# A change to a kernel

A Trainium2 kernel in raw Bass. Each change is traced through the code before it is run; then its result is given, and at the end why.

## The inputs

From the reference program:

~~~python
D_MODEL = 1024
BATCH = 1
SEQ = 256
DEPTH = 2
CHUNK = 64
EPS = 1e-6
N_A = DEPTH // 2
N_B = DEPTH - N_A
A_CHUNK = 128
A_DFF = 2 * D_MODEL
A_GROUPS = 8
A_GROUP_DIM = A_DFF // A_GROUPS
B_HEADS = 16
B_HEAD_DIM = D_MODEL // B_HEADS
N_LEFT_CHUNKS = 8
BAND = (N_LEFT_CHUNKS + 1) * CHUNK
MAX_REL = 256
ATTN_SCALE = B_HEAD_DIM ** -0.5
NEG_INF = -1e30
FFN_HIDDEN = -(-8 * D_MODEL // (3 * 256)) * 256
DEPTH_2 = 1
MEM_LEN = 256
HEAD_DIM = 64
NSA_HEADS = 8
NSA_KV_HEADS = 2
NSA_GROUP = NSA_HEADS // NSA_KV_HEADS
SB_HEADS = 8
MIX_WIDTH = (NSA_HEADS + SB_HEADS) * HEAD_DIM
CMP_LEN = 32
CMP_STRIDE = 16
CMP_HIDDEN = 256
SEL_BLOCK = 64
SEL_TOPK = 16
WINDOW = 512
Q_BLOCK = 128
ROT_DIM = HEAD_DIM // 4
ROPE_THETA = 500000.0
MEM_HEADS = 4
D_FF = 2816
NORM_EPS = 1e-6
NEG = -1e30
FORCE_SCORE = 1e4
KV_W = NSA_KV_HEADS * HEAD_DIM
IN_COLS = sum(IN_SPLITS)
_drawn_inputs = setup_inputs
def setup_inputs(seed=0):
    out = dict(first_inputs(seed))
    for name, value in second_inputs(seed + 1).items():
        if name != "x":
            out[name + "_2"] = value
    return out
def setup_inputs(seed=0):
    import zlib
    import numpy as np
    out = dict(_drawn_inputs(seed))
    spreads = {}
    factors = {'a_sgu_norm': 5.47,
     'kv_norm': 8.0,
     'b_norm': 8.0,
     'b_rel_bias': 5.303,
     'ffn_norm': 2.988,
     'nsa_q_norm_2': 8.0,
     'nsa_kc_norm_2': 8.0,
     'nsa_ks_norm_2': 8.0,
     'nsa_kw_norm_2': 8.0,
     'cmp_pos_k_2': 8.0,
     'cmp_pos_v_2': 3.128,
     'mem_x_norm_2': 8.0,
     'mem_kv_norm_2': 8.0,
     'mem_q_norm_2': 8.0,
     'mem_k_norm_2': 8.0,
     'ffn2_norm_2': 3.257}
    for name, (base, spread) in spreads.items():
        noise = np.random.default_rng([zlib.crc32(name.encode()), seed]).standard_normal(out[name].shape)
        drawn = base * np.exp(spread * noise) if base else spread * noise
        out[name] = __import__('jax').numpy.asarray(drawn.astype(out[name].dtype))
    for name, factor in factors.items():
        out[name] = (out[name] * factor).astype(out[name].dtype)
    return out
~~~

## The kernel

This version passes the check below. Parts that the changes do not touch are left out, as marked.

~~~python
from collections import deque
from contextlib import ExitStack
import concourse.bass as bass
import numpy as np
from concourse import mybir
ACT = mybir.ActivationFunctionType
ALU = mybir.AluOpType
AX = mybir.AxisListType
F32 = mybir.dt.float32
F32R = mybir.dt.float32r
I32 = mybir.dt.int32
D = 1024
EPS = 1e-6
# ... lines 14 to 28 left out
    def put(self, eng, fn, after=(), signal=True):
# ... lines 30 to 35 left out
    def pe(self, fn, after=(), signal=False):
        return self.put("pe", fn, after, signal)
    def act(self, fn, after=()):
        return self.put("act", fn, after)
    def dve(self, fn, after=()):
        return self.put("dve", fn, after)
    def pool(self, fn, after=()):
        before = [(self.sem["pool"], self.n["pool"], "pool")] if self.n["pool"] else []
        return self.put("pool", fn, [*after, *before])
    def dma(self, fn, sem, value, after=()):
        self.q["sp"].append((tuple(after), fn, sem, 16))
        return (sem, value, sem.name)
    def now(self):
        return [(self.sem[e], n, e) for e, n in self.n.items() if n]
    def run(self, eng, e):
        seen = {}
        for after, fn, sem, inc in self.q[eng]:
# ... lines 53 to 61 left out
class Weights:
    def __init__(self, Q, raw, raw_sem, half_sem, slots, units):
        self.Q, self.raw, self.raw_sem, self.half_sem, self.units = Q, raw, raw_sem, half_sem, units
# ... lines 65 to 69 left out
        self.ready = deque()
# ... lines 71 to 100 left out
        for _ in range(n):
            if self.begin():
                self.end()
    def begin(self):
        i = self.n_split
        f = self.slot() if i < self.limit else None
        if not f:
            return False
        self.free.remove(f)
        self.n_split += 1
        cols = self.units[i][1]
        raw = self.raw_of(i)
        (hi, lo), last_use = f
        t_hi = self.Q.act(lambda e: e.activation(hi[:, 0:cols], raw, ACT.Copy), [self.loaded[i], *last_use])
        self.begun.append((i, f, t_hi))
        return True
    def end(self):
        if not self.begun:
            return
        i, f, t_hi = self.begun.popleft()
        cols = self.units[i][1]
        raw = self.raw_of(i)
        (hi, lo), last_use = f
        t_lo = self.Q.dve(
            lambda e: e.tensor_tensor(lo[:, 0:cols], raw, hi[:, 0:cols].bitcast(F32), ALU.subtract),
            [self.loaded[i], *last_use, t_hi],
        )
        n, half = self.place[i]
        self.raw_read[n % NRAW] += [t_hi, t_lo]
        self.ready.append((hi, lo, (t_hi, t_lo), f[0], cols))
        if i >= HALVES or half:
            self.load()
# ... lines 133 to 140 left out
    def give(self, slot, last_use):
        self.extra = slot
        self.free.append((slot, tuple(last_use)))
# ... lines 144 to 150 left out
def block(nc, io, out, upto=99):
    ctx = ExitStack()
    sem = lambda name: ctx.enter_context(nc.semaphore(name))
    Q = Queues(sem)
    base = 16512
    K = 1024
# ... lines 157 to 159 left out
    slots, slot_at = [], []
# ... lines 161 to 168 left out
    xT = (at("xThi", [128, 8, 256], F32R, off), at("xTlo", [128, 8, 256], F32R, off + 8 * K))
# ... lines 170 to 183 left out
    PS = [ctx.enter_context(nc.psum_tensor(f"ps{i}", [128, 512], F32)) for i in range(8)]
    ps_free = [()] * 8
    junk_free, tmp_free, xT_free = [], [[], []], [[], []]
    GB, XB, DB = (0, 1), (2, 3), ((4, 5), (6, 7))
    n_stat = [0]
    def stat(n=1):
        n_stat[0] += n
        assert n_stat[0] <= 608
        return stats[:, n_stat[0] - n:n_stat[0]]
# ... lines 193 to 198 left out
    mhalf = stat()
    t_mhalf = Q.pool(lambda e: e.memset(mhalf, -0.5))
    def load(dst, src, name, after=()):
# ... lines 202 to 207 left out
    t_x = [[load_x(0, 0)], []]
# ... lines 209 to 245 left out
    W = Weights(Q, raw, [sem(f"raw{i}") for i in range(NRAW)], [sem(f"raw_half{i}") for i in range(HALVES // 2)], slots[:5], units)
    for _ in range(HALVES):
        W.load()
    t_x[1] = [load_x(1, h) for h in range(2)]
    for _ in range(NRAW - HALVES // 2):
        W.load()
    def mm(ps, w, m, start, stop, after=(), signal=False):
        return Q.pe(lambda e: e.matmul(ps, w, m, start=start, stop=stop), after, signal)
    def three(ps, a, b, start, stop, after=(), signal=False):
# ... lines 255 to 257 left out
    def transposes(bank, srcs, after):
        tok = None
        for i, s in enumerate(srcs):
            tok = Q.pe(
                lambda e, i=i, s=s: e.transpose(PS[bank][:, 128 * i:128 * i + 128], s, ident[:, :]),
                [t_ident, *after, *ps_free[bank]] if i == 0 else (), i == len(srcs) - 1,
            )
        return tok
# ... lines 266 to 270 left out
        ss = stat()
# ... lines 272 to 274 left out
    def rms(t):
        ss, t_ss = square_sum(x[t][:, :], D, t_x[t])
        return rsqrt_mean(ss, D, [t_ss])
    def turn_half(a, h, bank, after):
        return transposes(bank, [a[:, 128 * (4 * h + i):128 * (4 * h + i) + 128] for i in range(4)], after)
    def turn(a, banks, after):
        return [turn_half(a, h, banks[h], [after[h]]) for h in range(2)]
    def turn_x(t, banks):
        return turn(x[t], banks, t_x[t])
    def scaled_half(t, h, bank, t_t, g, t_g, parts, free):
        hi, lo = (a[:, 4 * h:4 * h + 4, 128 * t:128 * t + 128] for a in parts)
        t_m = Q.dve(
            lambda e: e.tensor_tensor(
                tmp[h][:, :, :], PS[bank][:, :].rearrange("p (k n) -> p k n", k=4),
                g[:, 4 * h:4 * h + 4].unsqueeze(2).to_broadcast([128, 4, 128]), ALU.mult),
            [t_t, t_g, *tmp_free[h]],
        )
        ps_free[bank] = [t_m]
        yield
        t_hi = Q.act(lambda e: e.activation(hi, tmp[h][:, :, :], ACT.Copy), [t_m, *free])
        yield
        t_lo = Q.dve(lambda e: e.tensor_tensor(lo, tmp[h][:, :, :], hi.bitcast(F32), ALU.subtract), [t_m, t_hi, *free])
        tmp_free[h] = [t_lo]
        return [t_hi, t_lo]
    def scaled_steps(t, banks, t_t, g, t_g, parts, free):
        halves = [scaled_half(t, h, banks[h], t_t[h], g, t_g, parts, free) for h in range(2)]
        for s in halves:
            next(s)
        ready = []
# ... lines 304 to 309 left out
    def scaled_xT(*args):
        return now(scaled_steps(*args))
    def residual_half(t, h, t_d, bank, factor):
        xs = x[t][:, 512 * h:512 * h + 512]
        ps = PS[bank][:, :]
        if factor == 1.0:
            tok = Q.dve(lambda e: e.tensor_tensor(xs, ps, xs, ALU.add), [t_d, t_x[t][h]])
        else:
            tok = Q.dve(lambda e: e.scalar_tensor_tensor(out=xs, in0=ps, scalar=factor, in1=xs, op0=ALU.mult, op1=ALU.add), [t_d, t_x[t][h]])
        ps_free[bank] = [tok]
        t_x[t][h] = tok
    def residual(t, t_d, banks, factor):
        for h in range(2):
            residual_half(t, h, t_d[h], banks[h], factor)
    def project(bank, parts, ready, pair, cols=512, kts=range(8), last=False):
# ... lines 325 to 352 left out
    def project_steps(bank, parts, ready, pair, cols=512, n=2):
# ... lines 354 to 358 left out
    def now(steps):
        while True:
            try:
                next(steps)
            except StopIteration as stop:
                return stop.value
    def ahead(steps, n):
        for _ in range(n):
            next(steps, None)
# ... lines 368 to 379 left out
        def __init__(self, t_d0, tail, banks, factor, spare=DB[0], long=False):
# ... lines 381 to 383 left out
    def enter(end, wants, first, norm=norm_of):
        banks = XB, end.spare
        ready, r = [[], []], [None, None]
# ... lines 387 to 389 left out
        else:
            t_d = end.tail(0)
        t_t = [turn_x(0, banks[0]), None]
        ready[0].append(scaled_xT(0, banks[0], t_t[0], *wants(0)))
        if end.long:
            t_d = now(end.tail)
# ... lines 396 to 403 left out
        t_d = t_d + end.tail(1)
# ... lines 405 to 407 left out
        t_t[1] = turn_x(1, banks[1])
# ... lines 409 to 420 left out
    def rms_rows(rb, rb8, r, t_r, done, banks):
# ... lines 422 to 425 left out
        t_t = [transposes(banks[t], [junk[:, 128 * t:128 * t + 128]], [t_b[t]]) for t in range(2)]
        junk_free[:] = [t_t[1]]
        yield
        toks = []
# ... lines 430 to 435 left out
    def gmlp():
# ... lines 437 to 463 left out
        def spatial_weights(t):
            r, t_r = rsqrt_mean(ssv[t][0], 2048, [ssv[t][1]])
            hi, lo = (flat(a) for a in wsp[t])
            t_m = Q.dve(lambda e: e.tensor_scalar(junk[:, :], flat(ws), r, None, op0=ALU.mult), [t_r, t_ws, *junk_free])
# ... lines 468 to 475 left out
        t_t = turn_x(0, XB)
        warm(6)
        steps = scaled_steps(0, XB, t_t, gain(0), t_gain, xT, [])
# ... lines 479 to 484 left out
        ready = now(steps)
        W.end()
        pr = [(*rms(0), ready)]
# ... lines 488 to 490 left out
        t_t = turn_x(1, DB[0])
        pair += [W.take(), W.take()]
        t_p0 = [project(GB[0], half_of(xT, 0), ready, pair, 512, range(4, 8))]
        ready = scaled_xT(1, DB[0], t_t, gain(0), t_gain, xT, [])
        pr.append((*rms(1), ready))
        t_p0.append(project(GB[1], half_of(xT, 1), ready, pair, last=True))
        W.begin()
        for c in range(4):
# ... lines 499 to 505 left out
            for t in range(2):
                r, t_r, ready = pr[t]
# ... lines 508 to 511 left out
                t_g = Q.act(lambda e, g=g, r=r, bank=bank: e.activation(g, PS[bank][:, :], ACT.Gelu, scale=r), [t_p, t_r, *ub_free[t]])
# ... lines 513 to 517 left out
                ss, t_ss = square_sum(g, 512, [t_g])
                t_lo = Q.dve(lambda e, hi=hi, lo=lo, g=g: e.tensor_tensor(lo, g, hi.bitcast(F32), ALU.subtract), [t_g, t_hi])
                ub_free[t] = [t_lo, t_ss]
                if c:
                    s2 = stat()
                    t_ss = Q.pool(lambda e, a=ssv[t][0], ss=ss, s2=s2: e.tensor_tensor(s2, a, ss, ALU.add), [t_ss, ssv[t][1]])
                    ss = s2
# ... lines 525 to 536 left out
        def u_project(c, t, pair, t_gs):
            r, t_r, ready = pr[t]
# ... lines 539 to 547 left out
            t_m = Q.dve(lambda e: e.tensor_tensor(m, PS[sp_bank][:, :], gs[c % 2][:, :], ALU.mult), [t_sp, t_gs, *tmp_free[t]])
# ... lines 549 to 561 left out
        uv, t_d = [None, None], [None, None]
# ... lines 563 to 589 left out
        t_d0 = down(DB[0], uvT[0], t_uvT[0], dn, range(4), False, True)
        def tail(h):
            if h:
                W.end()
            tok = down_bank(h, DB[1][h], uvT[1], t_uvT[1], dn, range(4), False, True)
            if h:
                drop(dn, tok)
            return [tok]
        return End(t_d0, tail, DB, 1.0)
    def ffn(k, end, done, wants, factor, norm=norm_of, hook=None):
# ... lines 600 to 604 left out
        t_hT, t_hid, t_d = [None, None], [None, None], [None, None]
        def gated(t, t_p, r, t_r):
            bank = GB[t]
            t_s = Q.act(lambda e: e.activation(sil[t][:, :], PS[bank][:, 0:256], ACT.Silu, scale=r), [t_p, t_r, *sil_free[t]])
# ... lines 609 to 619 left out
        def first(half, r, t_r, ready):
# ... lines 621 to 624 left out
        pr, _, _ = enter(end, wants, first, norm)
# ... lines 626 to 653 left out
        t_d0 = down(DB[0], hT[0], t_hT[0], dn, range(2), False, True)
        def tail(h):
            tok = down_bank(h, DB[1][h], hT[1], t_hT[1], dn, range(2), False, True)
            if h:
                drop(dn, tok)
            return [tok]
        return End(t_d0, tail, DB, factor)
    def attention(end, done, done_own):
# ... lines 662 to 665 left out
        sb = [at(f"a_s{i}", [128, 384], F32, o + 1536 * i) for i in range(4)]
# ... lines 667 to 674 left out
        V = [at(f"a_v{t}", [128, D], F32, o + 4 * K * t) for t in range(2)]
# ... lines 676 to 678 left out
        bias = [at(f"a_b{i}", [128, 4, 256], F32, o + 4 * K * i) for i in range(2)]
# ... lines 680 to 685 left out
        def load_bias(g):
            b = bias[g % 2]
            src = bass.AP(tensor=io["rel"].tensor, offset=513 * 4 * g + 129, ap=[[1, 128], [513, 4], [1, 256]])
            t = Q.dma(lambda e: e.dma_start(b[:, :, :], src), sem_b[g % 2], 16 * (g // 2 + 1), [*done, *bias_free[g % 2]])
# ... lines 690 to 692 left out
        def keep_v(g, t, t_p):
            bank = GB[t]
            t_e = Q.act(lambda e: e.activation(V[t][:, 512 * g:512 * g + 512], PS[bank][:, :], ACT.Copy, scale=pr[t][0]), [t_p, pr[t][1], *done])
# ... lines 696 to 699 left out
        def project_kq(g, what, pair, bank):
            dst, free, parts, scale = (kT, kT_free, xT, rb) if what == "k" else (qT, qT_free, qx, rb8)
# ... lines 702 to 704 left out
            t_e = Q.dve(lambda e: e.tensor_tensor(d[:, :, :], PS[bank][:, :].rearrange("p (a b) -> p a b", a=2),
# ... lines 706 to 712 left out
        def scores(g):
            b = bias[g % 2]
            cols = ((slice(0, 256), slice(0, 256)), (slice(256, 384), slice(0, 128)))
            t_n, t_e = {}, {}
            t_pn[g] = []
            nm, sm, rc = stat(8), stat(8), stat(8)
            W.begin()
            for i in range(0, 4, 2):
                mx = stat(4)
# ... lines 722 to 744 left out
            for i in range(0, 4, 2):
                t_c = Q.dve(lambda e, i=i: e.reciprocal(rc[:, 2 * i:2 * i + 4], sm[:, 2 * i:2 * i + 4]), [t_e[i]])
# ... lines 747 to 752 left out
        t_o = {}
        def mix(g, fill):
            t_pt = {}
            def turn(j):
                bank = XB[j % 2]
                t_t = transposes(bank, [sb[j][:, 128 * i:128 * i + 128] for i in range(3)], [t_pn[g][j]])
                sb_free[j] = [t_t]
                d = PT[j % 2]
                put = (lambda e: e.activation(flat(d), PS[bank][:, 0:384], ACT.Copy)) if j % 2 else (
                    lambda e: e.tensor_copy(flat(d), PS[bank][:, 0:384]))
                t_pt[j] = (Q.act if j % 2 else Q.dve)(put, [t_t, *PT_free[j % 2]])
                ps_free[bank] = [t_pt[j]]
            def pv(h):
                p = PT[h % 2]
                v = [V[t][:, 256 * g + 64 * h:256 * g + 64 * h + 64] for t in range(2)]
                ps = PS[O_bank][64 * (h % 2):64 * (h % 2) + 64, 256 * (h // 2):256 * (h // 2) + 256]
                mm(ps[:, 0:128], v[0], p[:, 2, :], True, True, [t_pt[h], t_V[0][g // 2], t_V[1][g // 2], *(ps_free[O_bank] if h == 0 else ())])
                mm(ps[:, 128:256], v[0], p[:, 0, :], True, False)
                tok = mm(ps[:, 128:256], v[1], p[:, 1, :], False, True, (), True)
                PT_free[h % 2] = [tok]
                return tok
            turn(0)
            turn(1)
            fill(1)
            pv(0)
            turn(2)
            pv(1)
            turn(3)
            fill(1)
            pv(2)
            tok = pv(3)
            t_o[g] = split_evac(PS[O_bank][:, :], [a[:, 2 * g:2 * g + 2, :].rearrange("p a b -> p (a b)") for a in oT], [tok], done)
            ps_free[O_bank] = t_o[g]
# ... lines 786 to 788 left out
        def first(half, r, t_r, ready):
# ... lines 790 to 792 left out
        pr, banks, t_t = enter(end, with_gain(1), first)
# ... lines 794 to 798 left out
        t_p = project(GB[1], half_of(xT, 1), pr[1][2][0], pair_v)
# ... lines 800 to 814 left out
        t_p = now(project_kq(0, "k", pair_k, 0))
        pair_q = pair_of()
        t_p = now(project_kq(0, "q", pair_q, 1))
        def others():
# ... lines 819 to 834 left out
            for u in range(2):
                for g0, g1 in ((0, 2), (2, 3)):
                    while len(wo) < g1:
                        wo.append(W.take())
                    for h in range(2):
                        for g in range(g0, g1):
                            t = down_bank(h, O_banks[u][h], half_of(oT, u), t_o[g], wo, range(2 * g, 2 * g + 2), g == 0, False)
                            if u and h:
                                W.release(wo[g], t)
                            yield
        wo = []
        O_banks = ((0, 1), (4, 5))
        steps = others()
        fill = lambda n: ahead(steps, n)
        fill(1)
        for g in range(4):
# ... lines 851 to 853 left out
            mix(g, fill)
# ... lines 855 to 859 left out
        W.begin()
        t_d0 = [down_bank(h, O_banks[0][h], half_of(oT, 0), t_o[3], wo, range(6, 8), False, True) for h in range(2)]
        def tail(h):
            tok = down_bank(h, O_banks[1][h], half_of(oT, 1), t_o[3], wo, range(6, 8), False, True)
            if h:
                drop(wo[3:], tok)
            return [tok]
        return End(t_d0, tail, O_banks, 1.0, (6, 7))
    class Own:
        pass
    M = Own()
    def own_memory():
# ... lines 872 to 879 left out
        M.causal = put("causal", [128, 256])
        M.strict = put("strict", [128, 3, 128])
        M.tri = put("tri", [128, 128])
        M.ones = put("ones", [128, 128])
        M.cmask = put("cmask", [128, 2, 2, 30])
        M.iota16 = put("iota16", [128, 15], I32)
        M.pos = put("pos", [128, 3], I32)
        M.posf = put("posf", [128, 3])
        M.freq = put("freq", [128, 8])
        M.ang = put("ang", [128, 3, 2, 8])
        M.cyc = put("cyc", [128, 3, 2, 8])
        M.cs = put("cs", [128, 3, 32])
        M.kmT = put("kmT", [128, 2, 256])
        M.vm = [put(f"vm{t}", [128, 256]) for t in range(2)]
        M.gmk = put("gmk", [128, 64])
        M.gmq = put("gmq", [128, 64])
        M.fixed = o
        M.mem = [put(f"mem{t}", [128, D]) for t in range(2)]
        M.mT = (put("mThi", [128, 8, 256], F32R), put("mTlo", [128, 8, 256], F32R))
        M.kv = [put(f"kv{t}", [128, 256]) for t in range(2)]
        M.gfin = put("gfin", [128, D])
        assert o <= END, (o, END)
    def mixer_constants(done):
        lt = [t_iota]
        M.t_const = [
            Q.pool(lambda e: e.memset(M.causal[:, 0:128], 0.0), done),
            Q.pool(lambda e: e.tensor_scalar(M.causal[:, 128:256], iota_t[:, :], 0.0, NEG, op0=ALU.is_gt, op1=ALU.mult), lt),
            Q.pool(lambda e: e.memset(M.strict[:, 1, :], 0.0)),
            *[Q.pool(lambda e, i=i: e.tensor_scalar(M.strict[:, i, :], iota_t[:, :], 0.0, NEG, op0=ALU.is_le, op1=ALU.mult), lt) for i in (0, 2)],
# ... lines 909 to 913 left out
        for t in range(2):
            for h in range(2):
                M.t_const.append(Q.pool(lambda e, t=t, h=h: e.tensor_scalar(
                    M.cmask[:, t, h, 15 * h:15 * h + 15], M.iota16[:, :], 128.0 * t - 31.0, NEG, op0=ALU.is_gt, op1=ALU.mult)))
        M.t_const = [M.t_const[-1]]
        t_p = Q.pool(lambda e: e.memset(M.pos[:, 2:3], 0))
        p = io["positions"]
        s = sem("ld_pos")
        for t in range(2):
            t_l = Q.dma(lambda e, t=t: e.dma_start(M.pos[:, t:t + 1], p[128 * t:128 * t + 128].unsqueeze(1), allow_slow_non_contiguous=True), s, 64, done)
# ... lines 924 to 928 left out
        yield
        t = Q.dve(lambda e: e.tensor_copy(M.posf[:, :], M.pos[:, :]), [t_l, t_p])
        sh = [128, 3, 2, 8]
        t = Q.dve(lambda e: e.tensor_tensor(M.ang[:, :, :, :], M.posf[:, :].unsqueeze(2).unsqueeze(3).to_broadcast(sh),
                                            M.freq[:, :].unsqueeze(1).unsqueeze(1).to_broadcast(sh), ALU.mult), [t, t_f])
        for i in range(2):
            t_c = Q.dve(lambda e, i=i: e.tensor_scalar(M.cyc[:, :, i, :], M.ang[:, :, i, :], 1.0 / (2 * np.pi), 0.25 * i, op0=ALU.mult, op1=ALU.add), [t])
        w, a = (v[:, :, :, :].rearrange("p a b c -> p (a b c)") for v in (M.cyc, M.ang))
        t = Q.dve(lambda e: e.tensor_scalar(w, w, ROUND, None, op0=ALU.add), [t_c])
        t = Q.dve(lambda e: e.tensor_scalar(w, w, -ROUND, None, op0=ALU.add), [t])
        for c in TWO_PI:
            t = Q.dve(lambda e, c=c: e.scalar_tensor_tensor(out=a, in0=w, scalar=-c, in1=a, op0=ALU.mult, op1=ALU.add), [t])
        t = Q.dve(lambda e: e.tensor_scalar(M.ang[:, :, 1, :], M.ang[:, :, 1, :], float(np.float32(np.pi / 2)), None, op0=ALU.add), [t])
        t = Q.dve(lambda e: e.tensor_scalar(a, a, PI, -PI, op0=ALU.min, op1=ALU.max), [t])
        t = Q.act(lambda e: e.activation(a, a, ACT.Sin), [t])
# ... lines 944 to 960 stand in the diff
        w = scratch
        sh = [rows, n, 8]
        t1 = Q.dve(lambda e: e.tensor_tensor(w[:, :, 0:8], a[:, :, 8:16], cs[:, 16:24].unsqueeze(1).to_broadcast(sh), ALU.mult), after)
        t2 = Q.dve(lambda e: e.tensor_tensor(w[:, :, 8:16], a[:, :, 0:8], cs[:, 24:32].unsqueeze(1).to_broadcast(sh), ALU.mult), after)
        t = Q.dve(lambda e: e.tensor_tensor(a[:, :, 0:16], a[:, :, 0:16], cs[:, 0:16].unsqueeze(1).to_broadcast([rows, n, 16]), ALU.mult), [*after, t1, t2])
        return Q.dve(lambda e: e.tensor_tensor(a[:, :, 0:16], a[:, :, 0:16], w, ALU.add), [t])
    def gain_rows(dst, name, after):
# ... lines 968 to 974 stand in the diff
        pr = []
        free_banks = XB[1], GB[0]
        for t in range(2):
            ss, t_ss = square_sum(M.mem[t][:, :], D, [t_l[t]])
            r, t_r = rsqrt_mean(ss, D, [t_ss])
            t_t = turn(M.mem[t], free_banks, [t_l[t], t_l[t]])
            pr.append((r, t_r, scaled_xT(t, free_banks, t_t, gain(8), t_gain, M.mT, done)))
            yield
        pair = [W.take(), W.take()]
        t_n = []
        for t in range(2):
            r, t_r, ready = pr[t]
            bank = GB[t]
            t_p = project(bank, half_of(M.mT, t), ready, pair)
            t_e = Q.act(lambda e, t=t, r=r, bank=bank: e.activation(M.kv[t][:, :], PS[bank][:, 0:256], ACT.Copy, scale=r), [t_p, t_r, *done])
            M.t_vm = Q.act(lambda e, t=t, r=r, bank=bank: e.activation(M.vm[t][:, :], PS[bank][:, 256:512], ACT.Copy, scale=r), [t_p, t_r, *done])
# ... lines 991 to 993 left out
            n, t_s = now(head_norm(k, 4, M.gmk[:, :].unsqueeze(1).to_broadcast([128, 4, 64]), [t_g], b, [t_e], 128, junk_free))
            junk_free[:] = [t_s]
            t_n.append(n)
        drop(pair, t_p)
        yield
        for t in range(2):
            bank = free_banks[t]
            t_t = transposes(bank, [M.kv[t][:, 128 * i:128 * i + 128] for i in range(2)], [t_n[t]])
            M.t_kmT = Q.dve(lambda e, t=t, bank=bank: e.tensor_copy(M.kmT[:, :, 128 * t:128 * t + 128], PS[bank][:, 0:256].rearrange("p (a b) -> p a b", a=2)), [t_t, *done])
            ps_free[bank] = [M.t_kmT]
    def final_norm(done):
        t_gf = load(M.gfin[:, :], io["final_norm"].unsqueeze(0).to_broadcast([128, D]), "gfin", done)
        gg = stat(8)
        t_gg = Q.dve(lambda e: e.tensor_tensor(gg, gain(10), gain(5), ALU.mult), [t_gain])
        def norm(t, t_turned):
            r, t_r = rms(t)
            t_x[t] = 2 * [Q.dve(lambda e: e.scalar_tensor_tensor(out=x[t][:, :], in0=x[t][:, :], scalar=r, in1=M.gfin[:, :], op0=ALU.mult, op1=ALU.mult),
                                [t_turned, t_r, t_gf, *t_x[t]])]
            r2, t_r2 = rms(t)
            rr = stat()
            return rr, Q.pool(lambda e: e.tensor_tensor(rr, r, r2, ALU.mult), [t_r2])
        return norm, lambda t: (gg, t_gg, xT, xT_free[t])
    def mixer(end):
# ... lines 1017 to 1029 left out
        QK = [put(f"QK{t}", [128, 12, 64]) for t in range(2)]
# ... lines 1031 to 1060 left out
        done_own = Q.now()
        t_gQK = []
        sg = sem("ld_gqk")
        for name, h, n in (("nsa_q_norm", 0, 8), ("nsa_ks_norm", 8, 2), ("nsa_kw_norm", 10, 2)):
            t_gQK = [Q.dma(lambda e, name=name, h=h, n=n: e.dma_start(gQK[:, h:h + n, :], io[name].unsqueeze(0).unsqueeze(0).to_broadcast([128, n, 64])), sg, 48, done_own)]
        t_pe = load(pe_[:, :, :], io["cmp_pe"], "pe", done_own)
        t_w2 = load(w2[:, :, :, :], io["cmp_w2"], "w2", done_own)
        t_gkc = load(gkc[:, :], io["nsa_kc_norm"].unsqueeze(0).to_broadcast([30, 64]), "gkc", done_own)
# ... lines 1069 to 1072 left out
        def keep(t, dst, cols, t_p):
            bank = GB[t]
            r, t_r, _ = pr[t]
            tok = Q.act(lambda e: e.activation(dst, PS[bank][:, 0:cols], ACT.Copy, scale=r), [t_p, t_r, *done_own])
            ps_free[bank] = [tok]
            return tok
        def first(half, r, t_r, ready):
            first.t_p = project(GB[0], half_of(xT, 0), ready, pair, 512, range(4 * half, 4 * half + 4))
        t_CA = []
        def turn_c(t):
            bank = XB[t]
# ... lines 1084 to 1107 left out
        def compress_hidden(kv, t_F, bank):
# ... lines 1109 to 1115 left out
            t_g = Q.act(lambda e: e.activation(H1[:, :], PS[bank][0:30, 0:256], ACT.Gelu_apprx_tanh), [tok, *t_H1[0]])
            ps_free[bank] = [t_g]
            return t_g
        def compress_out(kv, t_g, bank):
# ... lines 1120 to 1122 left out
            t_e = Q.dve(lambda e: e.tensor_copy(flat(H1T), PS[bank][:, 0:60]), [t_t, *t_H1[1]])
# ... lines 1124 to 1128 left out
        def key_of(ps, tok, bank):
# ... lines 1130 to 1132 left out
            t_n, _ = yield from head_norm(a, 1, gkc[:, :].unsqueeze(1), [t_gkc], ksq[:, :, :], [t_k], 30)
            t_n = rope(a, 1, M.cs[0:30, 2, :], kw_[:, :, :], [t_n, M.t_cs], 30)
            return Q.dve(lambda e: e.tensor_copy(kraw[:, 1, :], kraw[:, 0, :]), [t_n])
        def turn_key(t_n, bank):
            t_t = Q.pe(lambda e: e.transpose(PS[bank][:, 0:30], kraw[:, :, :].rearrange("p a b -> p (a b)"), ident[0:30, 0:30]), [t_n, *ps_free[bank]], True)
            t_c = Q.dve(lambda e: e.tensor_copy(kcT[:, :], PS[bank][:, 0:30]), [t_t, *done_own])
# ... lines 1139 to 1141 left out
        def norm_qk(t):
            a = QK[t][:, :, :]
            sc = junk[:, 0:768].rearrange("p (h d) -> p h d", h=12)
            steps = head_norm(a, 12, gQK[:, :, :], t_gQK, sc, t_QK[t], 128, junk_free)
            junk_free[:] = [next(steps)]
            yield
            t_n, _ = now(steps)
# ... lines 1149 to 1161 left out
        def project_s(what, i, pair):
            bank = GB[i]
            dst, scale = (sT[0], rb8) if what == "q" else (sT[1], rb)
# ... lines 1165 to 1207 left out
        t_w = {}
        def nsa_scores(f, j, turn=None):
            mx, nm, sm, rc = stat(6), stat(6), stat(6), stat(6)
# ... lines 1211 to 1223 left out
            for n, (cs, *_) in enumerate(pieces):
                t_e = Q.act(lambda e, n=n, cs=cs: e.activation(
# ... lines 1226 to 1236 left out
        t_pt = [None, None]
# ... lines 1238 to 1252 left out
        t_o = {}
# ... lines 1254 to 1256 left out
        def nsa_mix(f, t_v):
            for j in range(2):
# ... lines 1259 to 1262 left out
                steps = [[(vs[0], d[:, 512:640]), (vw[0], d[:, 640:768]), (vcmp[:, :], d[0:30, 768:896])],
# ... lines 1264 to 1291 left out
        W.begin()
        W.begin()
        pr, _, _ = enter(end, with_gain(6), first)
        done_mem = Q.now()
        done_mem += W.withdraw()
        W.end()
        t_rb = rms_rows(rb, rb8, [p[0] for p in pr], [p[1] for p in pr], done_own, (6, 7))
        ahead(t_rb, 1)
        W.end()
        t_E1[0] = keep(0, E1[0][:, :], 512, first.t_p)
        c = [turn_c(0), turn_c(1)]
        next(c[0])
        t_p = project(GB[1], half_of(xT, 1), pr[1][2][0], pair)
        drop(pair, t_p)
        t_E1[1] = keep(1, E1[1][:, :], 512, t_p)
        next(c[1])
        W.pump(2)
        pair = pair_of()
        for t in range(2):
            t_p = project(GB[t], half_of(xT, t), pr[t][2][0], pair)
            now(c[t])
            q = QK[t][:, 0:8, :].rearrange("p (f k) d -> p k f d", k=2)
            r, t_r, _ = pr[t]
            t_q = Q.act(lambda e, q=q, r=r, bank=GB[t]: e.activation(q, PS[bank][:, :].rearrange("p (k f d) -> p k f d", k=2, f=4), ACT.Copy, scale=r),
                        [t_p, t_r, *done_mem])
            ps_free[GB[t]] = [t_q]
            t_s = Q.act(lambda e, t=t: e.activation(QK[t][:, 8:10, :].rearrange("p h d -> p (h d)"), E1[t][:, 256:384], ACT.Copy), [t_E1[t], *done_mem])
            t_QK[t] = [t_q, t_s]
        drop(pair, t_p)
        t_rb = now(t_rb)
# ... lines 1322 to 1324 left out
        for t in range(2):
            t_p = project(GB[t], half_of(xT, t), pr[t][2][0], pair, 280)
# ... lines 1327 to 1329 left out
            t_QK[t].append(Q.act(lambda e, t=t: e.activation(QK[t][:, 10:12, :].rearrange("p h d -> p (h d)"), E2[t][:, 0:128], ACT.Copy), [t_E2[t], *done_mem]))
# ... lines 1331 to 1334 left out
        next(n[0])
        pair = pair_of()
        now(project_s("k", 0, pair))
        next(n[1])
        t_p = now(project_s("k", 1, pair))
        drop(pair, t_p)
        W.pump(1)
        t_g = compress_hidden(0, t_F[0], DB[0][0])
        W.begin()
        pair = [W.take()]
        q_ = project_s("q", 0, pair)
        ahead(q_, 1)
        kc = compress_out(0, t_g, XB[0])
        next(kc)
        now(n[0])
        W.end()
        pair.append(W.take())
        ahead(q_, 1)
        key = key_of(*now(kc), XB[0])
        now(q_)
        next(key)
        now(n[1])
        W.pump(1)
        lent = W.lend()
        o = next(a for s, a in zip(slots, slot_at) if s is lent[0])
        L = [put(f"L{f}", [128, 2, 384]) for f in range(4)]
        q_ = project_s("q", 1, pair)
        ahead(q_, 1)
        z = [stick_scores(0, (4, 5)), stick_scores(1, (6, 7))]
        t_p = now(q_)
        drop(pair, t_p)
        t_n = now(key)
# ... lines 1367 to 1370 left out
        t_g = compress_hidden(1, t_F[1], GB[0])
        turn_qk(1)
        W.begin()
        z = [stick_scores(2, (4, 5)), stick_scores(3, (6, 7))]
        vc = compress_out(1, t_g, XB[0])
        next(vc)
        t_kcT = turn_key(t_n, XB[1])
        for f in range(2):
            t_a[2 + f] = stick_logs(2 + f, ((4, 5), (6, 7))[f], z[f], z[1])
        vc = now(vc)
        t_v = Q.dve(lambda e: e.tensor_copy(vcmp[:, :], vc[0]), [vc[1], *done_own])
        ps_free[XB[0]] = [t_v]
        W.end()
        done_c = Q.now()
        sb_free, PT_free = [done_c, done_c], [done_c, done_c]
        for t in range(2):
            g = G[:, t, :]
            tok = Q.act(lambda e, t=t, g=g: e.activation(g, E2[t][:, 256:280], ACT.Exp, scale=-1.0), [t_E2[t], *done_own])
            tok = Q.dve(lambda e, g=g: e.tensor_scalar(g, g, 1e38, 1.0, op0=ALU.min, op1=ALU.add), [tok])
            t_G[t] = Q.dve(lambda e, g=g: e.reciprocal(g, g), [tok])
        logs = stick_softplus(range(4), t_a)
        next(logs)
        ws = [nsa_scores(0, 0)]
        pair = pair_of()
        project_sv(0, pair)
        ws.append(nsa_scores(0, 1))
        now(logs)
        ws[0]()
        t_p = project_sv(1, pair)
        drop(pair, t_p)
# ... lines 1401 to 1411 stand in the diff
                wo.update({i: W.take() for i in (0, 2)})
                W.end()
                out_bank(0, 0, range(0, 2), True, False)
            if f < 3:
                ws = [nsa_scores(f + 1, 0, (f, 0))]
            else:
                nsa_turn(f, 0)
                W.begin()
                out_bank(0, 1, range(0, 2), True, False)
                W.end()
            t_A = stick_sums(f)
            nsa_turn(f, 1)
            W.begin()
            if f < 3:
                ws[0]()
                ws.append(nsa_scores(f + 1, 1))
            else:
                wo.update({i: W.take() for i in (1, 3)})
                for h in range(2):
                    out_bank(0, h, [2], False, False)
            W.end()
            if f < 3:
                ws[1]()
            nsa_mix(f, t_v)
# ... lines 1436 to 1458 stand in the diff
            a = at("y_" + name, shape, dt, o)
            o += int(np.prod(shape[1:])) * 4
            o += -o % 32
            return a
        q = [put(f"q{t}", [128, 4, 64]) for t in range(2)]
        qT = put("qT", [128, 2, 256])
        sb = [put(f"sb{i}", [128, 4, 256]) for i in range(2)]
        PT = [put(f"PT{i}", [128, 4, 128]) for i in range(2)]
# ... lines 1467 to 1499 stand in the diff
                bank = banks[j % 2]
# ... lines 1501 to 1516 stand in the diff
            t_pt = []
            for f in range(2):
                bank = banks[f]
                t_t = transposes(bank, [sb[t][:, 2 * f + i // 2, 128 * (i % 2):128 * (i % 2) + 128] for i in range(4)], [t_w[t][f]])
                t_pt.append(Q.act(lambda e, f=f, bank=bank: e.activation(flat(PT[f]), PS[bank][:, :], ACT.Copy), [t_t, *PT_free[f]]))
                ps_free[bank] = [t_pt[f]]
            return t_pt
        def mix(t, t_pt, bank):
            for f in range(2):
                for j in range(2):
                    h = 2 * f + j
                    ps = PS[bank][64 * j:64 * j + 64, 128 * f:128 * f + 128]
                    for i in range(2):
                        tok = mm(ps, M.vm[i][:, 64 * h:64 * h + 64], PT[f][:, 2 * j + i, :], i == 0, i == 1,
                                 [t_pt[f], M.t_vm, *(ps_free[bank] if h == 0 else ())] if i == 0 and j == 0 else (), i == 1)
                PT_free[f] = [tok]
# ... lines 1533 to 1576 stand in the diff
        return End(t_d0, tail(), (XB, DB[1]), 1.0, DB[0], True)
    def with_gain(g):
        return lambda t: (gain(g), t_gain, xT, xT_free[t])
    end = gmlp()
    done = Q.now()
    end = ffn(0, end, done, with_gain(3), 1.0)
    if upto > 1:
        end = attention(end, done, Q.now())
        done = Q.now()
        end = ffn(1, end, done, with_gain(4), 1.0)
    if upto > 2:
        own_memory()
        norm, wants = final_norm(done)
        steps, consts = mem_keys(done), mixer_constants(done)
        def beside(c):
            if c == 0:
                ahead(consts, 1)
            if c == MEM_CHUNK:
                W.pump(2)
            if 1 <= c <= MEM_CHUNK or c == MEM_CHUNK + 2:
                ahead(steps, 1)
            if c == MEM_CHUNK + 4:
# ... lines 1599 to 1611 stand in the diff
    residual(1, end.tail(0) + end.tail(1), end.banks[1], end.factor)
    oout = out.rearrange("(t p) d -> t p d", p=128)
    fin = []
    for t in range(2):
        for h in range(2):
            cs = slice(512 * h, 512 * h + 512)
            fin.append(Q.dma(lambda e, t=t, cs=cs: e.dma_start(oout[t][:, cs], x[t][:, cs]), sem(f"st{t}{h}"), 16, [t_x[t][h]]))
    Q.q["sp"].append((tuple(fin), None, None, 0))
    with nc.Block() as blk:
        @blk.sync
        def _(e):
            Q.run("sp", e)
        @blk.tensor
        def _(e):
            Q.run("pe", e)
        @blk.scalar
        def _(e):
            Q.run("act", e)
        @blk.vector
        def _(e):
            Q.run("dve", e)
        @blk.gpsimd
        def _(e):
            Q.run("pool", e)
def pack(inputs):
# ... lines 1637 to 1640 left out
    def rows(w, n):
# ... lines 1642 to 1647 left out
    io["w_u"] = rows(w_in[:, :2048], 4)
    io["w_v"] = rows(w_in[:, 2048:], 4)
# ... lines 1650 to 1654 left out
    io["w_bk"], io["w_bv"], io["w_bq"] = rows(w_kv[:, :1024], 2), rows(w_kv[:, 1024:], 2), rows(a["b_w_q"][0], 2)
    io["w_bo"] = tall(a["b_w_o"][0])
    io["rel"] = a["b_rel_bias"][0]
    def gate_up(g, u):
        return rows(c(_np.stack([g.reshape(1024, 11, 256), u.reshape(1024, 11, 256)], axis=2)).reshape(1024, 5632), 11)
# ... lines 1660 to 1670 left out
    for n, lo, hi in (("Q", 0, 512), ("A", 512, 1024), ("B", 1024, 1304), ("sq", 1304, 1816), ("sk", 1816, 2328), ("sv", 2328, 2840)):
        io["w_" + n] = rows(w[:, lo:hi], 1)
# ... lines 1673 to 1680 left out
    io["w_mkv"] = rows(_np.concatenate([a["mem_wk_2"][0], a["mem_wv_2"][0]], axis=1), 1)
    io["w_mq"] = eights(a["mem_wq_2"][0])[0, 0]
    io["w_mo"] = tall(a["mem_wo_2"][0])
    for n in ("nsa_q_norm", "nsa_kc_norm", "nsa_ks_norm", "nsa_kw_norm", "mem_q_norm", "mem_k_norm"):
# ... lines 1685 to 1689 left out
def kernel(**inputs):
    import concourse.bacc as _bacc
    from concourse import mybir as _mybir
    from concourse.bass_utils import run_bass_kernel_spmd as _run
# ... lines 1694 to 1699 left out
~~~

## The check

Each version is built for the chip and then run in the instruction-level simulator with its race detector on. The run must end, and the outputs must be finite and agree with the reference within bounds. A version can fail by a data race, a semaphore race, a deadlock, NaN or inf, wrong values, a read of memory that it has not written, or a refusal by the build. The simulator fills memory that was never written with NaN and refuses most reads of bytes that still belong to an earlier tile.

## Change 1, to the kernel above

~~~diff
--- before.py
+++ after.py
@@ -944,17 +944,17 @@
         Q.dve(lambda e: e.tensor_copy(M.cs[:, :, 0:16].rearrange("p a (b c) -> p a b c", b=2), M.ang[:, :, 1:2, :].to_broadcast(sh)), [t])
         Q.dve(lambda e: e.tensor_scalar(M.cs[:, :, 16:24], M.ang[:, :, 0, :], -1.0, None, op0=ALU.mult), [t])
         M.t_cs = Q.dve(lambda e: e.tensor_copy(M.cs[:, :, 24:32], M.ang[:, :, 0, :]), [t])
-    def head_norm(a, n, g, t_g, scratch, after, rows=128, scratch_free=()):
+    def head_rms(a, n, scratch, after, rows=128, scratch_free=()):
         p = slice(0, rows)
         ss, m, r = stat(n)[p], stat(n)[p], stat(n)[p]
-        sh = [rows, n, 64]
         t = Q.act(lambda e: e.activation(scratch, a, ACT.Square), [*after, *scratch_free])
-        t = Q.dve(lambda e: e.tensor_reduce(ss, scratch, AX.X, ALU.add), [t])
-        t_s = t
-        t = Q.pool(lambda e: e.tensor_scalar(m, ss, 1.0 / 64, EPS, op0=ALU.mult, op1=ALU.add), [t])
-        t = Q.pool(lambda e: e.tensor_tensor(r, m, mhalf[p].to_broadcast([rows, n]), ALU.pow), [t, t_mhalf])
+        t_s = Q.dve(lambda e: e.tensor_reduce(ss, scratch, AX.X, ALU.add), [t])
+        t = Q.pool(lambda e: e.tensor_scalar(m, ss, 1.0 / 64, EPS, op0=ALU.mult, op1=ALU.add), [t_s])
+        return r, Q.pool(lambda e: e.tensor_tensor(r, m, mhalf[p].to_broadcast([rows, n]), ALU.pow), [t, t_mhalf]), t_s
+    def head_norm(a, n, g, t_g, scratch, after, rows=128, scratch_free=()):
+        r, t, t_s = head_rms(a, n, scratch, after, rows, scratch_free)
         yield t_s
-        t = Q.dve(lambda e: e.tensor_tensor(a, a, r.unsqueeze(2).to_broadcast(sh), ALU.mult), [t])
+        t = Q.dve(lambda e: e.tensor_tensor(a, a, r.unsqueeze(2).to_broadcast([rows, n, 64]), ALU.mult), [t])
         t = Q.dve(lambda e: e.tensor_tensor(a, a, g, ALU.mult), [t, *t_g])
         return t, t_s
     def rope(a, n, cs, scratch, after, rows=128):
@@ -968,7 +968,8 @@
         return load(dst, io[name].unsqueeze(0).to_broadcast([128, 64]), name, after)
     def mem_keys(done):
         t_g = gain_rows(M.gmk[:, :], "mem_k_norm", done)
-        M.t_gmq = gain_rows(M.gmq[:, :], "mem_q_norm", done)
+        t_gq = gain_rows(M.gmq[:, :], "mem_q_norm", done)
+        t_g = Q.pool(lambda e: e.tensor_tensor(M.gmk[:, :], M.gmk[:, :], M.gmq[:, :], ALU.mult), [t_g, t_gq])
         min_ = io["mem"].rearrange("(t p) d -> t p d", p=128)
         t_l = [load(M.mem[t][:, :], min_[t], f"mem{t}", done) for t in range(2)]
         yield
@@ -1401,11 +1402,15 @@
         xT_free[:] = [[t_p], [t_p]]
         oS = [a[:, 0:4, :] for a in xT]
         wo = {}
-        def out_bank(t, h, fs, first, last):
+        def out_steps(t, h, fs, first, last):
             for which, parts in ((0, oT), (1, oS)):
                 lhs = [a[:, :, 128 * t:128 * t + 128] for a in parts]
                 tok = down_bank(h, DB[t][h], lhs, t_o[which, fs[-1]], [wo.get(2 * which + i) for i in range(2)], fs, first and which == 0, last and which == 1)
+                if which == 0:
+                    yield
             return tok
+        def out_bank(*args):
+            return now(out_steps(*args))
         ws[1]()
         for f in range(4):
             if f == 3:
@@ -1436,23 +1441,23 @@
             tok = stick_mix(f, t_A)
         W.free.append((lent[0], (tok,)))
         t_d0 = [out_bank(0, h, [3], False, True) for h in range(2)]
+        t_d1 = []
         def tail():
-            toks = []
             for i, fs in enumerate((range(0, 2), range(2, 4))):
                 for h in range(2):
-                    t = out_bank(1, h, fs, i == 0, i == 1)
+                    t = yield from out_steps(1, h, fs, i == 0, i == 1)
                     if i:
-                        toks.append(t)
+                        t_d1.append(t)
                     if h:
                         drop([wo[i], wo[2 + i]], t)
+                        if i:
+                            W.give(slots[5], [t])
+                            xT_free[1] = [t]
                     yield
-            W.give(slots[5], [toks[1]])
-            xT_free[1] = [toks[1]]
-            return toks
         xT_free[0] = [t_d0[1]]
         W.pump(1)
-        return t_d0, tail()
-    def to_mem(t_d0, rest):
+        return t_d0, tail(), t_d1
+    def to_mem(t_d0, rest, t_d1):
         o = M.fixed
         def put(name, shape, dt=F32):
             nonlocal o
@@ -1467,33 +1472,26 @@
         oT = (put("oThi", [128, 2, 256], F32R), put("oTlo", [128, 2, 256], F32R))
         assert o <= END
         done = Q.now()
-        wants = with_gain(7)
-        pr, t_q, nq, t_w, t_o = [None, None], [None, None], [None, None], [None, None], [None, None]
+        g, t_g, parts, _ = with_gain(7)(0)
+        t_q, t_e, r_q, t_w, t_o = ([None, None] for _ in range(5))
         PT_free = [done, done]
-        def normed(t, banks):
-            t_t = turn_x(t, banks)
-            ready = scaled_xT(t, banks, t_t, *wants(t))
-            pr[t] = (*rms(t), ready)
-        def queries(t):
-            r, t_r, ready = pr[t]
+        def queries(t, r, t_r, ready):
             bank = 0
             t_p = project(bank, half_of(xT, t), ready, wq, 256)
             xT_free[t] = [t_p]
-            t_e = Q.act(lambda e: e.activation(q[t][:, :, :].rearrange("p h d -> p (h d)"), PS[bank][:, 0:256], ACT.Copy, scale=r), [t_p, t_r, *done])
-            ps_free[bank] = [t_e]
+            t_e[t] = Q.act(lambda e: e.activation(q[t][:, :, :].rearrange("p h d -> p (h d)"), PS[bank][:, 0:256], ACT.Copy, scale=r), [t_p, t_r, *done])
+            ps_free[bank] = [t_e[t]]
             if t:
                 drop(wq, t_p)
             b = junk[:, 0:256].rearrange("p (h d) -> p h d", h=4)
-            steps = head_norm(q[t][:, :, :], 4, M.gmq[:, :].unsqueeze(1).to_broadcast([128, 4, 64]), [M.t_gmq], b, [t_e], 128, junk_free)
-            junk_free[:] = [next(steps)]
-            yield
-            nq[t], _ = now(steps)
+            *r_q[t], t_s = head_rms(q[t][:, :, :], 4, b, [t_e[t]], 128, junk_free)
+            junk_free[:] = [t_s]
         def turn_q(t, bank):
-            t_t = transposes(bank, [q[t][:, 2 * i:2 * i + 2, :].rearrange("p h d -> p (h d)") for i in range(2)], [nq[t]])
+            t_t = transposes(bank, [q[t][:, 2 * i:2 * i + 2, :].rearrange("p h d -> p (h d)") for i in range(2)], [t_e[t]])
             t_q[t] = Q.act(lambda e: e.activation(qT[:, :, 128 * t:128 * t + 128], PS[bank][:, 0:256].rearrange("p (a b) -> p a b", a=2), ACT.Copy, scale=0.125), [t_t, *done])
             ps_free[bank] = [t_q[t]]
         def scores(t, banks):
-            nm, sm, rc = stat(4), stat(4), stat(4)
+            mx, nm, sm, rc = stat(4), stat(4), stat(4), stat(4)
             t_s = {}
             for j in range(4):
                 p = slice(64 * (j % 2), 64 * (j % 2) + 64)
@@ -1501,16 +1499,18 @@
                 t_s[j % 2] = mm(PS[bank][:, 256 * (j // 2):256 * (j // 2) + 256], qT[p, j // 2, 128 * t:128 * t + 128], M.kmT[p, j // 2, :], True, True,
                                 [t_q[t], M.t_kmT, *ps_free[bank]] if j < 2 else (), j >= 2)
             for i in range(2):
-                m = nm.rearrange("p (a b) -> p b a", b=2)[:, i, :]
+                m = mx.rearrange("p (a b) -> p b a", b=2)[:, i, :]
                 t_m = Q.dve(lambda e, i=i, m=m: e.tensor_reduce(m, PS[banks[i]][:, :].rearrange("p (a b) -> p a b", a=2), AX.X, ALU.max, negate=True), [t_s[i]])
+            r, t_r = r_q[t]
+            t_m = Q.dve(lambda e: e.tensor_tensor(nm, mx, r, ALU.mult), [t_m, t_r])
             yield
             for j in range(4):
                 bank = banks[j % 2]
-                t_e = Q.act(lambda e, j=j, bank=bank: e.activation(sb[t][:, j, :], PS[bank][:, 256 * (j // 2):256 * (j // 2) + 256], ACT.Exp,
-                                                                    bias=nm[:, j:j + 1], accum_out=sm[:, j:j + 1]), [t_m, *done])
-                ps_free[bank] = [t_e]
+                t_x = Q.act(lambda e, j=j, bank=bank: e.activation(sb[t][:, j, :], PS[bank][:, 256 * (j // 2):256 * (j // 2) + 256], ACT.Exp,
+                                                                    bias=nm[:, j:j + 1], scale=r[:, j:j + 1], accum_out=sm[:, j:j + 1]), [t_m, *done])
+                ps_free[bank] = [t_x]
             yield
-            t_c = Q.dve(lambda e: e.reciprocal(rc, sm), [t_e])
+            t_c = Q.dve(lambda e: e.reciprocal(rc, sm), [t_x])
             t_w[t] = [Q.dve(lambda e, f=f: e.tensor_tensor(sb[t][:, 2 * f:2 * f + 2, :], sb[t][:, 2 * f:2 * f + 2, :],
                                                            rc[:, 2 * f:2 * f + 2].unsqueeze(2).to_broadcast([128, 2, 256]), ALU.mult), [t_c]) for f in range(2)]
         def turn_p(t, banks):
@@ -1533,44 +1533,53 @@
             t_o[t] = split_evac(PS[bank][:, 0:256].rearrange("p (a b) -> p a b", a=2), half_of(oT, t), [tok], done)
             ps_free[bank] = t_o[t]
         residual(0, t_d0, DB[0], 1.0)
-        ahead(rest, 1)
-        normed(0, XB)
-        ahead(rest, 1)
+        ahead(rest, 2)
+        t_t = turn_x(0, XB)
+        ready = scaled_xT(0, XB, t_t, g, t_g, parts, xT_free[0])
+        r = rms(0)
+        ahead(rest, 2)
         wq = [W.take()]
         W.begin()
-        c = [queries(0), queries(1)]
-        next(c[0])
+        W.end()
+        queries(0, *r, ready)
+        ahead(rest, 1)
+        turn_q(0, 1)
         W.begin()
-        t_d = now(rest)
-        now(c[0])
-        W.end()
-        turn_q(0, 1)
-        residual(1, t_d, DB[1], 1.0)
-        W.begin()
+        ahead(rest, 1)
+        residual_half(1, 0, t_d1[0], DB[1][0], 1.0)
         s = [scores(0, XB), scores(1, DB[1])]
         next(s[0])
-        t_t = turn_x(1, DB[0])
-        ready = scaled_xT(1, DB[0], t_t, *wants(1))
-        next(s[0])
-        pr[1] = (*rms(1), ready)
+        ahead(rest, 1)
+        halves = []
+        for h in range(2):
+            if h:
+                ahead(rest, 1)
+                residual_half(1, 1, t_d1[1], DB[1][1], 1.0)
+                ready = [now(halves[0])]
+            t_t = turn_half(x[1], h, DB[0][h], [t_x[1][h]])
+            halves.append(scaled_half(1, h, DB[0][h], t_t, g, t_g, parts, xT_free[1]))
+            next(halves[h])
+            if not h:
+                next(s[0])
+            next(halves[h])
+        ready.append(now(halves[1]))
         now(s[0])
-        next(c[1])
+        queries(1, *rms(1), ready)
+        W.end()
         t_pt = turn_p(0, XB)
-        mix(0, t_pt, 1)
+        turn_q(1, 1)
+        mix(0, t_pt, DB[0][0])
+        next(s[1])
         wo = [W.take()]
         t_d0 = down(XB, half_of(oT, 0), t_o[0], wo, range(2), True, True)
-        now(c[1])
-        W.end()
-        turn_q(1, DB[0][0])
-        next(s[1])
         next(s[1])
         now(s[1])
-        t_pt = turn_p(1, DB[1])
         def tail():
+            t_pt = turn_p(1, DB[1])
             mix(1, t_pt, 1)
             yield
+            W.begin()
             W.end()
-            W.begin()
             t_d = down(DB[1], half_of(oT, 1), t_o[1], wo, range(2), True, True)
             drop(wo, t_d[1])
             return t_d
@@ -1599,13 +1608,13 @@
                 ahead(consts, 1)
         end = ffn(2, end, Q.now(), wants, 0.5, norm, beside)
     if upto > 3:
-        t_d0, steps = mixer(end)
+        t_d0, steps, t_d1 = mixer(end)
         end = End(t_d0, None, DB, 1.0)
         if upto == 4:
-            t_d = now(steps)
-            end.tail = lambda h: t_d[h:h + 1]
+            now(steps)
+            end.tail = lambda h: t_d1[h:h + 1]
     if upto > 4:
-        end = to_mem(t_d0, steps)
+        end = to_mem(t_d0, steps, t_d1)
     if upto > 5:
         end = ffn(3, end, Q.now(), with_gain(9), 0.5)
     residual(0, end.t_d0, end.banks[0], end.factor)
~~~

### Trace

1. The diff in order.
 - `head_rms` is split out of `head_norm`; same scratch, stats and Act/DVE/Pool chain.
 - `mem_keys`: a Pool multiply puts `M.gmq` into `M.gmk`; `M.t_gmq` goes.
 - `out_steps` is a generator with a yield between the `oT` and `oS` parts; `out_bank` drains it.
 - The mixer's `tail` uses `yield from`, fills `t_d1`, and does `W.give` and `xT_free[1] = [t]` before its last yield.
 - `to_mem`: `g, t_g, parts`, `t_e`, `r_q`; raw q is turned; `scores` gains `mx`, a DVE product and `scale=r`.
 - The `to_mem` driver interleaves `rest`, halves of tile 1 and banks 0-7; `mix(0)` goes to bank 4; `turn_p(1)` moves into `tail`.
 - The callers pass `t_d1`.

2. `head_rms`: Square waits `[*after, *scratch_free]`, the reduce waits `[t]`, Pool scales, then the pow waits `[t, t_mhalf]`. It returns `r`, the pow token and `t_s`. The left side `*r_q[t], t_s` stores `[r, token]`. `head_norm` still yields `t_s` first and returns `(t, t_s)`. The chain is the old one.

3. `mem_keys`: who orders the in-place Pool product on `M.gmk`? It waits both loads, `[t_g, t_gq]`, and the key `head_norm` receives `[t_g]`, now the Pool token. Both operands are F32 SBUF rows [128, 64], legal for Pool. The DMAs are queued before the Pool wait, so the wait points backwards only.

4. Algebra. Old score: 0.125·(q·r·gq)·(k·rk·gk). New: qT holds 0.125·q, kmT holds k·rk·gk·gq, and r multiplies inside Exp through `scale=r[:, j:j + 1]`. `mx` is the negated maximum, `nm = mx*r` with r positive, so the exponent is r·(s − max). `mx` for i=0 fills heads 0 and 2, for i=1 heads 1 and 3, which matches `j % 2` and `j // 2`. The multiply waits `[t_m, t_r]`; `t_m` is the later of two DVE reduces, so its count covers both. Each Exp waits the product's token. The values agree.

5. Yields of the new mixer tail. Each `out_steps` yields once after `which == 0`, and the tail yields once after it:
 - y1, y2: i=0, h=0
 - y3, y4: i=0, h=1
 - y5, y6: i=1, h=0; `t_d1[0]` is appended between them
 - y7, y8: i=1, h=1; `t_d1[1]`, `W.give` and `xT_free[1] = [t]` fall between them.
 At y7 only the `oT` part of bank 7 has been queued for f 2 and 3. The `oS` part is queued on the next advance.

6. The driver's advances: `ahead(rest, 2)` reaches y2, the next `ahead(rest, 2)` y4, then one to y5 after `queries(0)`, and one to y6 after `turn_q(0, 1)`. `residual_half(1, 0, t_d1[0], DB[1][0], 1.0)` therefore finds its token, and bank 6 is complete. After `next(s[0])` one more advance reaches y7. The loop's h=1 advance reaches y8 and `t_d1[1]` exists. No index error arises.

7. Banks: does interleaving cut an open accumulation? Banks 6 and 7 hold the open sums; turns and scores use 2 and 3, queries 0, turn_q 1, tile 1 halves 4 and 5. By the Trainium skill's page on PSUM, a `first_mm` clears only its own bank in the quadrants written, so the open sums survive. `scores(1, DB[1])` starts after both residual halves have put their tokens in `ps_free`. This suspicion closes.

8. Tile 0 of xT: `scaled_xT(0, ..., xT_free[0])` writes columns 0:128 behind `xT_free[0] = [t_d0[1]]`, the last tile 0 read. The pending tail matmuls read columns 128:256, hence no overlap.

9. Tile 1 of xT: is anything still reading it when half 0 is written? The mixer line is `oS = [a[:, 0:4, :] for a in xT]`, so the `oS` operand of tile 1 is `xT[:, 0:4, 128:256]`. In the loop at h=0, `scaled_half(1, h, DB[0][h], t_t, g, t_g, parts, xT_free[1])` binds `free` at once. `xT_free[1]` is then still `[t_p]` from `xT_free[:] = [[t_p], [t_p]]`, the sv projection, because the tail replaces it only between y7 and y8.

10. Following h=0: the first `next(halves[0])` queues the DVE multiply into `tmp[0]`. `next(s[0])` queues four Exps. The second `next(halves[0])` queues the Act copy into `hi`, which is `a[:, 4 * h:4 * h + 4, 128 * t:128 * t + 128]` = `xThi[:, 0:4, 128:256]`. It waits `[t_m, *free]`: the multiply, itself behind the h=0 transposes, and the old `t_p`.

11. Only then does h=1 run `ahead(rest, 1)`, which queues `down_bank(1, DB[1][1], lhs, ...)` for `which == 1`, fs 2 and 3, reading `oS` columns 128:256. Those planes lie inside the 0:4 that Act is writing. The body of `down_bank` is left out; its call passes `t_o[1, 3]`, made in the mixer, and weights already taken, and the bank is not in its first group.

12. Can some wait still order the pair? The Act copy comes before these matmuls in trace order, and none of its waits, nor of the Act instructions before it, can name a PE token not yet created. The matmuls' passed tokens predate the copy. PE queue order ties them to the transposes, while the Act write waits only for those transposes through DVE. Rebinding `xT_free[1] = [t]` later does not alter the generator's `free`, since it is a new list. The skill's overview states that engines run in parallel and synchronize only through semaphores, so `xThi` planes 2 and 3 are read by PE and written by Act unordered. The `lo` write, queued by `now(halves[0])`, waits `[t_m, t_hi, *free]` with the same stale `free`, and is likewise unordered against the `lo` reads.

13. Remaining places. Half 1 of tile 1 writes planes 4:8 with the fresh `xT_free[1]`. `queries(1)` receives ready tokens from both halves. `turn_p(1, DB[1])` in `tail` reads `t_w[1]` set by the last `now(s[1])`, and banks 6 and 7 are freed by the Exps. `mix(0)` uses bank 4 after half 0's multiply put its token in `ps_free`. The `W.begin`/`W.end` pairs touch left-out lines and show nothing certain.

14. Weighing: the algebra, banks and yield counts hold. The new early write of xT tile 1 half 0 carries a stale free token while the stick-output matmuls of bank 7 still have to read those bytes. The missing order is present on every schedule; wrong values would depend on timing. The race detector should be the first to object.

Verdict before the run: it fails with a data race (chance of passing: 4 in 100).

### Result

The version failed with a data race.

~~~text
RaceCondition: Single-core race (core 0)
WRITE(xThi_64) without proper synchronization with prior op READ(xThi_64) which is PE instruction #4937, but this WRITE is only synchronized with PE instructions through #4935.
Prior Instruction I-6306 :  PE Matmult out=[dt.float32@ps7_set:[[512, 128], [1, 512]]] in=[dt.float32r@wlo1_55_set+512:[[2048, 128], [1, 512]], dt.float32r@xThi_64_set+640:[[2048, 128], [1, 128]]] start_tensor_calc=False stop_tensor_calc=False tile_size=(128, 128) tile_position=(0, 0) 
Current Instruction I-8552 : ACT Activation wait:S[done_dve]>=771 out=[dt.float32r@xThi_64_set+128:[[2048, 128], [256, 4], [1, 128]]] in=[dt.float32@tmp0_67_set:[[512, 128], [1, 512]], 0, 1, 0] func=ActivationFunctionType.Copy  update:S[done_act]++1
~~~

## Trying a fix

Steps 9 to 12 found it: PE #4937 (I-6306) is a ps7 matmul from `which == 1`, reading xThi_64_set+640, plane 2 of tile 1. The Act write I-8552 covers planes 0:4 from +128, yet is synchronized only through PE #4935 because `free` holds the old `t_p`.

~~~diff
--- before.py
+++ after.py
@@ -1550,9 +1550,8 @@
         s = [scores(0, XB), scores(1, DB[1])]
         next(s[0])
-        ahead(rest, 1)
+        ahead(rest, 2)
         halves = []
         for h in range(2):
             if h:
-                ahead(rest, 1)
                 residual_half(1, 1, t_d1[1], DB[1][1], 1.0)
                 ready = [now(halves[0])]
~~~

Two advances reach the eighth yield before the loop, so `t_d1[1]` exists and `xT_free[1]` holds the last bank 7 matmul when both halves bind it; the hi and lo writes then wait for all `oS` reads. No W call lies between the old and new position, so the slot order stays. A hidden fault may remain in the early qT and sb writes, in `turn_p(1, DB[1])` moved past the next `Q.now()`, or in left-out lines. Chance of passing: 77 in 100.

The patched version passed the check.

The pass confirms the forecast: with both advances before the loop, neither half of tile 1 is written ahead of the `oS` reads. Both edits of the one hunk ran together; the patched version was not run on a chip. The patch cures the fault. It gives up part of the interleaving: bank 7's `oS` matmuls now precede half 0's transposes on PE, and half 0's copy waits for them. The hidden faults that the forecast allowed for did not show.

## Why change 1 failed

Before the change, `t_d = now(rest)` ran the mixer's tail to its end before tile 1 was written, so `xT_free[1] = [toks[1]]` was in place when the writes took their token.

The deciding rule, from the Trainium skill's overview page, is that engines run in parallel and synchronize only through semaphores, so a chip could also read overwritten planes (not run).

The trace in hindsight. Steps 9 to 12 decided it.

Step 12 is false where it says the `lo` write is "likewise unordered against the `lo` reads". That write is a DVE instruction queued by `now(halves[0])`, after `residual_half(1, 1, t_d1[1], DB[1][1], 1.0)`, also on DVE. The residual waits `t_d1[1]`, the token of bank 7's last matmul, so the `lo` write follows every `oS` read. Only the `hi` write races.

Step 11 left the body of `down_bank` unseen; the message's read at +640 confirms plane 2. Step 13 left the `W.begin`/`W.end` pairs open; the patched version passed with the same calls.

To carry over. When a pending generator is interleaved with a rewrite of a buffer it still reads, check at each write whether its free token, or another wait that it carries or that stands earlier on its engine's queue, covers the reads queued by later advances, and check which planes each half overlaps.
